# Two-layer conditioned transformer with token mixers and gated feed-forward blocks

A Trainium2 kernel in Tile, and a series of changes to it. Each change is traced through the code, then its result is given.

The residual stream stays in SBUF as `hlat` (512 tokens) and `hctx` (256 tokens). Each fp32 operand of `mm3` is split into a float32r high and low part, and `mm3` issues three TensorE matmuls per product into PSUM banks, which VectorE and ScalarE evacuate. `ffn` walks 22 hidden tiles in four groups: `hidden` makes gated activations, `out_phase` adds the gated projection to the residual, and modulation steps that fill columns of `self.mods` are interleaved by `pace`. `ffn_fast` computes most hidden tiles by seven half-size products, with weight sums formed by a plain DMA followed by an accumulating DMA in two rotating `sg` slots. Tile derives the semaphores from the reads and writes of each tile, so the order in which the code traces its instructions fixes which value a reader sees.

## The inputs

The reference program's inputs, by name, type and shape:

~~~text
x: float32 [1, 512, 1024]
c: float32 [1, 1024]
ctx: float32 [1, 256, 1024]
c_ctx: float32 [1024]
ada_w: float32 [2, 1024, 9216]
ada_b: float32 [2, 9216]
norm_ffn1: float32 [2, 1024]
norm_mix: float32 [2, 1024]
norm_ffn2: float32 [2, 1024]
ffn1_w_in: float32 [2, 1024, 5632]
ffn1_w_out: float32 [2, 2816, 1024]
ffn2_w_in: float32 [2, 1024, 5632]
ffn2_w_out: float32 [2, 2816, 1024]
mix_w_out: float32 [2, 1024, 1024]
even_w_in: float32 [1, 1024, 2592]
gla_gate_w: float32 [1, 2, 16, 384]
gla_gate_b: float32 [1, 2, 384]
gla_norm: float32 [1, 128]
odd_w_in: float32 [1, 1024, 3072]
conv_w: float32 [1, 3, 256]
conv_b: float32 [1, 256]
lambda_q1: float32 [1, 64]
lambda_k1: float32 [1, 64]
lambda_q2: float32 [1, 64]
lambda_k2: float32 [1, 64]
diff_norm: float32 [1, 128]
final_norm: float32 [1024]
~~~

## The kernel

This version passes the check below. Parts that the changes do not touch are left out, as marked.

~~~python
import math
from contextlib import ExitStack
import numpy as np
import concourse.bass as bass
import concourse.tile as tile
from concourse import mybir
from concourse.masks import make_identity
from concourse._compat import with_exitstack
F32 = mybir.dt.float32
F32R = mybir.dt.float32r
I32 = mybir.dt.int32
U8 = mybir.dt.uint8
BF16 = mybir.dt.bfloat16
AF = mybir.ActivationFunctionType
ALU = mybir.AluOpType
AX = mybir.AxisListType
P = 128
D = 1024
KD = 8
SEQ = 512
CTX = 256
TOK = SEQ + CTX
HID = 2816
NJ = HID // P
NMOD = 72
EPS = 1e-6
GRID_W = 64
GLA_HEADS = 6
DIFF_HEADS = 6
LAM_INIT = 0.8 - 0.6 * math.exp(-0.3 * 1)
EVEN_STRETCH = 1.2
WARM = 10
R1 = 7
HIP = 300
R2 = 5
FINAL_POOL = (1, 3, 5)
LATE = 3
EARLY_E = [(0, 0, 0, 2), (0, 2, 0, 2), (0, 4, 0, 2), (1, 0, 1, 1), (1, 1, 1, 1)]
EARLY_O = [(0, 0, 0, 2), (0, 2, 0, 2), (0, 4, 0, 2)]
NSPLIT = 3
CORE0 = 4
ADAP = 4
FIRST_W = [[0, 1], [2, 3], [], [], [], [], [], []]
FIRST_DMA = "s0 h0 w0 w1 s1 w2 w3 s2 h2 s3 s4 h4 s5 h6 s6 s7 x0 s8 s9 s10 s11 s12 s13 s14 s15"
FIRST_W0 = []
FIRST_ORDER = lambda x: x
FIRST_N = [(0, 0, 0), (0, 1, 1)] + [(0, 1, 2)] * 6 + [(0, 1, 1)] * 4 + [(0, 1, 0)] * 3 + [(0, 99, 0)]
FIRST_POOL = ()
WARMK = [0, 14, 4] + [0] * 13
H2 = [(SEQ, TOK), (0, SEQ)]
STATE_STEPS = [x for c0, c1 in zip([8, 9, 10, 11, 0, 1, 2, 3, 4, 5, 6], [9, 10, 11, 0, 1, 2, 3, 4, 5, 6, 7])
               for x in ((0, c0, c1), (1, (c0 < 8) * 7 + (c0 >= 8) * 19 - c0, (c0 < 8) * 7 + (c0 >= 8) * 19 - c0 - 1))]
ODD_STRETCH = 0.55
HEAD_POS = [0, 1, 3, 4, 5, 7]
CONV_POS = [2, 6]
FFN_GROUPS = [range(0, 6), range(6, 12), range(12, 18), range(18, 22)]
FAST_GROUPS = [range(2, 6), range(6, 10), range(10, 14), range(14, 18), range(18, 22)]
HALF = (TOK + 4) // 2
SH1, SC1, G1, SHM, SCM, GM, SH2, SC2, G2 = range(9)
class Normed:
    lag = 3
    def __init__(self, net, l, gsh, gsc, defer, scol=None):
        self.net, self.l, self.gsh, self.gsc, self.defer = net, l, gsh, gsc, defer
        self.scol = scol
        self.new = True
    def chunk(self, m, hf):
        n = self.net
        if self.new:
# ... lines 69 to 72 left out
            if self.defer:
                n.R = n.apool.tile([P, TOK + 4], F32, tag="R", name=n.nm("R"))
# ... lines 75 to 78 left out
        if self.defer:
            n.scale(self.l, self.gsc, hf, m)
    def done(self, hf):
        n = self.net
        n.exp_ln_tables()
# ... lines 84 to 89 left out
class Final:
    def __init__(self, net):
        self.net = net
    lag = 0
    def chunk(self, m, hf):
        pass
    def done(self, hf):
        self.net.final(hf)
class Net:
    def __init__(self, ctx, tc, a, out):
        self.ctx, self.tc, self.nc, self.a, self.out = ctx, tc, tc.nc, a, out
        self.uid = 0
        self.tmpw = 512
        self.turn = 1
        self.pin = False
    def nm(self, s):
        self.uid += 1
        return f"{s}_{self.uid}"
    def mmt(self, which=None):
        if which is None:
            self.turn ^= 1
            which = self.turn if self.both else 0
        return self.pss[which].tile([P, 512], F32, tag=f"mm{which}", name=self.nm("mm"))
    def psum(self, es, *bufs, norm=None):
        self.pss = [self.ps0] + [es.enter_context(self.tc.tile_pool(name=self.nm(f"ps{i}"), bufs=b, space=bass.MemoryType.PSUM))
# ... lines 115 to 117 left out
        if norm is None:
            pool = es.enter_context(self.tc.tile_pool(name=self.nm("psn"), bufs=1, space=bass.MemoryType.PSUM))
            self.psn = lambda: pool.tile([P, 512], F32, tag="n", name=self.nm("n"))
        else:
            self.psn = lambda: self.mmt(norm)
    def split(self, hi, lo, src):
        self.nc.scalar.activation(hi, src, AF.Copy)
        self.nc.vector.tensor_tensor(lo, src, hi.bitcast(F32), op=ALU.subtract)
    def load_w(self, src, n):
        return self.split_w(self.load_raw(src, n), n)
    def load_raw(self, src, n):
        raw = self.wraw.tile([P, n * P], F32, tag="w", name=self.nm("wr"))
# ... lines 130 to 134 left out
    def split_w(self, raw, n):
        hi = self.wsp.tile([P, n, P], F32R, tag="wh", name=self.nm("wh"))
        lo = self.wsp.tile([P, n, P], F32R, tag="wl", name=self.nm("wl"))
        rv = raw.rearrange("p (k c) -> p k c", c=P)
        self.nc.scalar.activation(hi, rv, AF.Copy)
        self.wl_engine.tensor_tensor(lo, rv, hi.bitcast(F32), op=ALU.subtract)
        return hi, lo
    def mm(self, *a, **k):
        i = self.nc.tensor.matmul(*a, **k)
        if self.pin:
            self.tc.keep_in_program_order(i)
    def transposes(self, ps, src):
        for i in range(3):
            t = self.nc.tensor.transpose(ps[:, i * P:i * P + P], src[:, i * P:i * P + P], self.ident)
            if self.pin:
                self.tc.keep_in_program_order(t)
    @staticmethod
    def run(gen):
        while True:
            try:
                next(gen)
            except StopIteration as e:
                return e.value
# ... lines 158 to 181 left out
    def alternate(*gens):
        gens = list(gens)
        waiting = 0
        while gens:
            g = gens.pop(0)
            for c in g:
                if c is None:
                    gens.append(g)
                    waiting += 1
                    if waiting >= len(gens):
                        waiting = 0
                        yield None
# ... lines 194 to 199 left out
    @staticmethod
    def take(gen, cost):
        while cost > 0:
            c = next(gen, None)
            if c is None:
                return
            cost -= c
            yield c
    def mm3(self, ps, w, rhs, start, stop, more=False):
        mm = self.mm
        mm(ps, w[0], rhs[0], start=start, stop=False, skip_group_check=more)
        mm(ps, w[0], rhs[1], start=False, stop=False, skip_group_check=more)
        mm(ps, w[1], rhs[0], start=False, stop=stop, skip_group_check=more)
    def chain(self, ps, w, acts, t0, t1, ks=None, start=True, stop=True):
        n = len(acts)
        for k in ks or range(n):
            self.mm3(ps, (w[0][:, k, :], w[1][:, k, :]),
                     (acts[k][0][:, t0:t1], acts[k][1][:, t0:t1]), start and k == 0, stop and k == n - 1)
            yield (t1 - t0) / 800
    def project(self, which, w, m, hf, c):
# ... lines 220 to 236 left out
        c = self.cpool.tile([P, 2], F32, tag="c", name=self.nm("c"), bufs=6)[:m]
# ... lines 238 to 241 left out
    def norm_late(self, hf=None):
        if self.pending:
            _, late, last = self.pending
            if hf is None or hf[0] < late[1] and late[0] < hf[1]:
                self.pending = None
                last.done(late)
    def evac(self):
        return self.tc.high_priority(offset=200000 if self.pin else 0)
    def acol(self, t):
        return t + 2 * (t >= self.scol)
    def scaled(self, dst, ps, hf):
        with self.evac():
            self.nc.vector.tensor_tensor(dst, ps, self.R[:ps.shape[0], hf[0]:hf[1]], op=ALU.mult)
    def hv(self, k, t0, t1):
        return self.hlat[:, k, t0:t1] if t0 < SEQ else self.hctx[:, k, t0 - SEQ:t1 - SEQ]
    def setup(self):
        ctx, tc, nc, a = self.ctx, self.tc, self.nc, self.a
        PS = bass.MemoryType.PSUM
        self.cp = ctx.enter_context(tc.tile_pool(name="cp", bufs=1))
        self.wraw = ctx.enter_context(tc.tile_pool(name="wraw", bufs=3))
        self.wsp = ctx.enter_context(tc.tile_pool(name="wsp", bufs=4))
        self.apool = ctx.enter_context(tc.tile_pool(name="apool", bufs=1))
        self.cpool = self.apool
        self.ps0 = ctx.enter_context(tc.tile_pool(name="ps0", bufs=3, space=PS))
# ... lines 266 to 269 left out
        self.hlat = cp.tile([P, KD, SEQ], F32, name="hlat")
        self.ctx_es = ExitStack()
        self.hctx = self.ctx_es.enter_context(tc.tile_pool(name="hcp", bufs=1)).tile([P, KD, CTX], F32, name="hctx")
        self.ones = cp.tile([P, P], F32, name="ones")
        nc.vector.memset(self.ones, 1.0)
        eps = cp.tile([P, 2], F32, name="eps")
        self.eps, self.gnorm = eps[:, 0:1], eps[:, 1:2]
        nc.vector.memset(self.eps, EPS)
        self.ident = cp.tile([P, P], F32, name="ident")
        make_identity(nc, self.ident)
        self.gains = cp.tile([P, 7, KD], F32, name="gains")
        self.adab = cp.tile([P, 2, NMOD], F32, name="adab")
        self.mods = [cp.tile([P, 2, NMOD], F32, name=f"mod{l}") for l in range(2)]
    def load_inputs(self, sp):
        nc, a = self.nc, self.a
        self.cs = sp.tile([P, KD, 32], F32, name="cs")
# ... lines 286 to 290 left out
        for x in FIRST_DMA.split():
            n = int(x[1:])
            if x[0] == "s":
                w = self.wn[n] = self.adap.tile([P, KD, P], F32, tag="ada", name=self.nm("wn"))
# ... lines 295 to 301 left out
    def first_norm(self, es, sp, halves):
        nc, a = self.nc, self.a
        pp = es.enter_context(self.tc.tile_pool(name="spp", bufs=1, space=bass.MemoryType.PSUM))
# ... lines 305 to 309 left out
        b1 = sp.tile([P, KD], F32, name="b1")
        nc.vector.tensor_scalar(b1, self.adab[:, 0, 8 * SC1:8 * SC1 + 8], 1.0, None, op0=ALU.add)
        def sums(g, kk):
            ps = pp.tile([P, P], F32, tag="a", name=self.nm("spa"), bufs=2)
# ... lines 314 to 319 left out
            row = sp.tile([P, P], F32, tag="row", name=self.nm("row"), bufs=2)
            self.tc.keep_in_program_order(nc.scalar.activation(row, ps, AF.Copy))
            return row
        def columns(g, kk, row):
            pt = pp.tile([P, P], F32, tag="b", name=self.nm("spb"))
            self.tc.keep_in_program_order(nc.tensor.transpose(pt, row, self.ident))
            m = sp.tile([P, 2], F32, tag="m", name=self.nm("m"), bufs=2)
# ... lines 327 to 334 left out
        e = sp.tile([P, KD, 2], F32, name="e")
# ... lines 336 to 342 left out
        self.R = self.apool.tile([P, TOK + 4], F32, tag="R", name=self.nm("R"))
# ... lines 344 to 348 left out
        def products(n, kk):
            for k, j in [x for x in todo if x[0] < kk and x[1] < len(ws)][:n]:
                todo.remove((k, j))
                self.mm3(pss[j], tuple(w[:, k, :] for w in ws[j]), tuple(x[:, :SEQ] for x in self.A[k]),
                         (k, j) in first, not any(x[1] == j for x in todo))
# ... lines 354 to 367 left out
        def split(js):
            for j in js:
                self.wl_engine = nc.gpsimd if j in FIRST_POOL else nc.vector
                ws.append(self.split_w(self.first_raw[j], KD))
# ... lines 372 to 398 left out
    def load_cond(self):
        nc, a = self.nc, self.a
        raw = self.wraw.tile([P, 1024], F32, tag="w", name=self.nm("craw"))
        for s in range(2):
            if s:
                raw = self.wraw.tile([P, 1024], F32, tag="w", name=self.nm("craw"))
            nc.sync.dma_start(raw, a["cond"][s:s + 1, :].to_broadcast([P, 1024]))
            self.tc.keep_in_program_order(nc.scalar.activation(self.cond[:, s, :], raw, AF.Silu))
    def mod_tile(self, l, n, streams):
        nc = self.nc
        w = self.adap.tile([P, 1024], F32, tag="ada", name=self.nm("ada"))
        nc.sync.dma_start(w, self.a["adaT"][l, n])
        for s in range(streams):
            junk = self.adaj.tile([P, 1024], mybir.dt.bfloat16, tag="junk", name=self.nm("junk"))
# ... lines 413 to 415 left out
    def mod_finish(self, l, g, streams):
        nc = self.nc
        for s in range(streams):
# ... lines 419 to 423 left out
            elif g in (G1, G2):
                nc.vector.tensor_scalar(m, m, 0.5, None, op0=ALU.mult)
    def mod_steps(self, items):
        steps = []
        for l, g, st in items:
            for i in range(8):
                def f(l=l, g=g, st=st, i=i):
                    self.mod_tile(l, 8 * g + i, st)
                    if i == 7:
                        self.mod_finish(l, g, st)
                steps.append(f)
        return steps
    @staticmethod
    def segs(t0, t1):
        r = []
        if t0 < SEQ:
            r.append((t0, min(t1, SEQ), 0))
        if t1 > SEQ:
            r.append((max(t0, SEQ), t1, 1))
        return r
    def norm_acc(self, k, hf, late=False):
# ... lines 445 to 447 left out
        if k == 0:
            acc = self.R[:, t0:t1] if late else self.tmp.tile([P, self.tmpw], F32, tag="t", name=self.nm("nacc"))
            nc.scalar.activation(acc[:, :w], self.hv(k, t0, t1), AF.Square)
            self.acc[hf] = acc
        else:
            acc = self.acc[hf]
            sq = self.tmp.tile([P, self.tmpw], F32, tag="t", name=self.nm("nsq"))
# ... lines 455 to 459 left out
    def sums(self, hf):
        w = hf[1] - hf[0]
        return [t[:, :w] for t in [self.acc[hf]] + [self.lastsq[hf]] * self.keep_last]
# ... lines 463 to 480 left out
    def tmpt(self, w):
        return self.tmp.tile([P, self.tmpw], F32, tag="t", name=self.nm("t"))[:, :w]
    def exp_ln_tables(self):
        self.tc.keep_in_program_order(self.nc.scalar.preload_act_table_set("natural_log_exp_and_others"))
    def modulate(self, l, gsh, gsc, hf, r, ks):
        nc = self.nc
        t0, t1 = hf
        for k in ks:
            hi, lo = self.A[k]
            for s0, s1, st in self.segs(t0, t1):
                G = self.mods[l][:, st, 8 * gsc + k:8 * gsc + k + 1]
                S = self.mods[l][:, st, 8 * gsh + k:8 * gsh + k + 1]
                n = s1 - s0
                t = self.tmp.tile([P, self.tmpw], F32, tag="t", name=self.nm("nt"))[:, :n]
# ... lines 495 to 500 left out
    def shift(self, l, gsh, k, streams):
# ... lines 502 to 504 left out
        S = self.mods[l][:, 0:streams, 8 * gsh + k]
        if streams == 1:
            S = S.to_broadcast([P, 2])
        if n == 4:
            S = S.unsqueeze(1).to_broadcast([P, 2, 2])
# ... lines 510 to 512 left out
    def scale(self, l, gsc, hf, k):
        nc = self.nc
        hi, lo = self.A[k]
        for s0, s1, st in self.segs(*hf):
            G = self.mods[l][:, st, 8 * gsc + k:8 * gsc + k + 1]
# ... lines 518 to 521 left out
    def new_acts(self):
        self.A = [(self.apool.tile([P, TOK + 4], F32R, tag=f"ah{k}", name=self.nm("ah")),
                   self.apool.tile([P, TOK + 4], F32R, tag=f"al{k}", name=self.nm("al"))) for k in range(KD)]
    def out_phase(self, l, g, w_out, c0, acts, halves, last, ready=None, early=()):
        nc = self.nc
        n = len(acts)
        def unit(m, w, hf, ps=None):
            t0, t1 = hf
            if ps is None:
                ps = self.mmt()
                yield from self.chain(ps[:, :t1 - t0], w, acts, t0, t1)
            for s0, s1, st in self.segs(t0, t1):
                gate = self.mods[l][:, st, 8 * g + m:8 * g + m + 1]
                hv = self.hv(m, s0, s1)
                with self.evac() if self.pin else self.tc.high_priority(offset=2000 if last else 0):
                    nc.vector.scalar_tensor_tensor(hv, ps[:, s0 - t0:s1 - t0], gate, hv, op0=ALU.mult, op1=ALU.add)
            if last:
                last.chunk(m, hf)
                self.norm_acc(m, hf, hf is halves[-1] and not isinstance(last, Final))
            yield 0
        if last:
            self.exp_ln_tables()
        per = 2 if 2 * n <= KD else 1
        src = self.a[w_out][l][:, :, c0 * P:(c0 + n) * P]
        load = lambda m: self.load_w(src[m:m + per] if per > 1 else src[m], n * per)
        part = lambda w, i: tuple(x[:, i * n:i * n + n, :] for x in w)
        if not last:
            for m in range(0, 8, per):
                w = load(m)
                for i in range(per):
                    for hf in halves:
                        yield from unit(m + i, part(w, i), hf)
            return
        assert per == 2
        raws = [self.load_raw(src[m:m + per], n * per) for m in range(0, 8, 2)]
        ws = [self.split_w(raws.pop(0), n * per) for _ in range(NSPLIT)]
        pss = {}
        for i, hf in enumerate(halves):
            if ready and i == 0:
                for j, m, which, ms in early:
                    ps = self.mmt(which)
                    w = halves[j][1] - halves[j][0]
                    for o in range(ms):
                        pss[j, m + o] = ps[:, o * w:o * w + w], m, ms
                        yield from self.chain(pss[j, m + o][0], part(ws[m // 2], m % 2 + o), acts, *halves[j],
                                              range(n - 1), o == 0)
            while ready and not ready(hf):
                yield None
            for m in range(8):
                if i and m == last.lag:
                    last.done(halves[i - 1])
                ps, m0, ms = pss.get((i, m), (None, 0, 0))
                for o in range(ms if m == m0 else 0):
                    yield from self.chain(pss[i, m + o][0], part(ws[m // 2], m % 2 + o), acts, *hf, [n - 1],
                                          stop=o == ms - 1)
                yield from unit(m, part(ws[m // 2], m % 2), hf, ps)
                if raws:
                    ws.append(self.split_w(raws.pop(0), n * per))
        if isinstance(last, Final):
            last.done(halves[-1])
        else:
            self.pending = [LATE, halves[-1], last]
    def hidden(self, l, w_in, batch, halves, first=None):
        nc, a = self.nc, self.a
        if first:
            ws, pss = first
        else:
            ws = [(self.load_w(a[w_in][l, j], KD), self.load_w(a[w_in][l, NJ + j], KD)) for j in batch]
        hs = []
        for j in batch:
            hs.append((self.hidp.tile([P, TOK], F32R, tag="hh", name=self.nm("hh")),
                       self.hidp.tile([P, TOK], F32R, tag="hl", name=self.nm("hl"))))
        cs = [[None, None] for _ in batch]
        n = len(batch)
        for i, hf in [(i, hf) for i in range(n) for hf in halves] if first else [(i, hf) for hf in halves for i in range(n)]:
            (wg, wu), (hh, hl), c = ws[i], hs[i], cs[i]
            t0, t1 = hf
            st = int(t0 >= SEQ)
            if first and t0 == 0:
                pg, pu = pss[i]
            else:
                which = 1 if first else None
                pg, c[0] = self.run(self.project(which, wg, P, hf, c[0]))
                pu, c[1] = self.run(self.project(which, wu, P, hf, c[1]))
            sg, su = self.tmpt(t1 - t0), self.tmpt(t1 - t0)
            self.scaled(sg, pg, hf)
            nc.scalar.activation(sg, sg, AF.Silu, bias=c[0][:, st:st + 1])
            self.scaled(su, pu, hf)
            nc.vector.scalar_tensor_tensor(sg, su, c[1][:, st:st + 1], sg, op0=ALU.add, op1=ALU.mult)
            self.split(hh[:, t0:t1], hl[:, t0:t1], sg)
        return hs
    def sums_of_acts(self, l, gsh, gsc, tp):
        nc = self.nc
        TA, T3 = [], []
        for kp in range(4):
            b = []
            for k in (kp, kp + 4):
                x = self.sg.tile([P, 1024], F32, tag="sg", name=self.nm("bt"))[:, :TOK + 4]
                for c0, c1, st in self.segs(0, TOK):
                    nc.scalar.activation(x[:, c0:c1], self.hv(k, c0, c1), AF.Copy,
                                         scale=self.mods[l][:, st, 8 * gsc + k:8 * gsc + k + 1])
                S = self.mods[l][:, 0:2, 8 * gsh + k].unsqueeze(1).to_broadcast([P, 2, 2])
                nc.scalar.activation(x[:, TOK:].rearrange("p (a b) -> p a b", b=2), S, AF.Copy)
# ... lines 625 to 629 left out
            TA.append(tuple(tp.tile([P, TOK + 4], F32R, name=self.nm(n)) for n in ("tah", "tal")))
# ... lines 631 to 635 left out
            T3.append(tuple(tp.tile([P, HALF], F32R, name=self.nm(n)) for n in ("t3h", "t3l")))
            self.split(*T3[-1], t3)
            self.split(*(x[:, HALF:] for x in self.A[kp]), t4)
        lo, hi = slice(0, HALF), slice(HALF, 2 * HALF)
        cut = lambda x, c: tuple(y[:, c] for y in x)
        return {1: [cut(self.A[k], lo) for k in range(4)], 2: [cut(self.A[k + 4], lo) for k in range(4)],
                3: [cut(self.A[k + 4], hi) for k in range(4)], 4: [cut(self.A[k], hi) for k in range(4)],
                5: [cut(x, lo) for x in TA], 6: [cut(x, hi) for x in TA], 7: T3}
    def ffn_fast(self, l, w_in, w_out, gate, gsh, gsc, halves, last):
        nc, a = self.nc, self.a
        win = a[w_in][l]
        hid = self.hidden(l, w_in, [0, 1], halves)
        with ExitStack() as es:
            tp = es.enter_context(self.tc.tile_pool(name=self.nm("tp"), bufs=1))
            rhs = self.sums_of_acts(l, gsh, gsc, tp)
            self.run(self.out_phase(l, gate, w_out, 0, hid, halves, None))
            end = FAST_GROUPS[-1][-1]
            R1, R2 = self.R[:, :HALF], self.R[:, HALF:]
            W, X, Y, G, U, sgs = {}, {}, {}, {}, {}, {}
            hid = []
            group = list(FAST_GROUPS)
            def half_sum(j):
                t = sgs[j] = self.sg.tile([P, 2, 512], F32, tag="sg", name=self.nm("sg"))
                if j >= 2:
                    SUM(t[:, 0, :], win[j][:, :512], win[NJ + j][:, :512])
                if j < end:
                    SUM(t[:, 1, :], win[NJ + j + 1][:, :512], win[NJ + j + 1][:, 512:])
            def SUM(out, x, y):
                nc.sync.dma_start(out, x)
                nc.gpsimd.dma_start(out, y, accum_op=ALU.add)
            def prep(j):
                if j <= end:
                    r = self.load_raw(win[j], KD)
                    w1 = self.split_w(r, KD)
                    s = sgs[j - 1][:, 1, :]
                    nc.vector.tensor_tensor(r[:, :512], r[:, :512], s, op=ALU.add)
                    nc.vector.tensor_tensor(r[:, 512:], r[:, 512:], r[:, :512], op=ALU.add)
                    w2 = self.split_w(r, KD)
                    W[j, 1], W[j, 2], W[j, 6], W[j, 3] = (w1, 0), (w1, 4), (w2, 0), (w2, 4)
                if j - 1 >= 2:
                    W[j - 1, 4] = self.load_w(win[NJ + j - 1][:, 512:], 4), 0
                if j <= end:
                    half_sum(j)
                    n = KD if j < end else 4
                    w3 = self.split_w(sgs[j].rearrange("p a b -> p (a b)")[:, :n * P], n)
                    W[j, 7], W[j + 1, 5] = (w3, 0), (w3, 4)
            def product(ps, j, i, start=True):
                (hi, lo), o = W.pop((j, i))
                self.pin = True
                for k in range(4):
                    self.mm3(ps, (hi[:, o + k, :], lo[:, o + k, :]), rhs[i][k], start and k == 0, k == 3, not start)
                self.pin = False
            def p5(j):
                Y[j] = self.mmt(0)[:, :HALF]
                U[j] = self.tmpt(TOK + 4)
                product(Y[j], j, 5)
                with hip():
                    nc.scalar.activation(U[j][:, HALF:], Y[j], AF.Copy)
# ... lines 694 to 699 left out
            def p3(j):
                product(Y[j], j, 3, False)
                with hip():
                    nc.scalar.activation(G[j][:, HALF:], Y.pop(j), AF.Copy)
            def p6(j):
                product(X[j], j, 6, False)
                g = G[j][:, HALF:]
                with hip():
                    nc.vector.tensor_tensor(g, X[j], g, op=ALU.add)
            def p2(j):
# ... lines 710 to 714 left out
                nc.vector.tensor_tensor(g, g, self.R, op=ALU.mult)
# ... lines 716 to 723 left out
            def p4(j):
                product(X[j], j, 4, False)
                g, u = G.pop(j), U.pop(j)
                with hip():
                    nc.vector.scalar_tensor_tensor(u[:, :HALF], X.pop(j), -1.0, R1, op0=ALU.mult, op1=ALU.mult)
                for t0, t1, st in self.segs(0, TOK):
                    nc.vector.scalar_tensor_tensor(g[:, t0:t1], u[:, t0:t1], u[:, TOK + st:TOK + st + 1], g[:, t0:t1],
                                                   op0=ALU.add, op1=ALU.mult)
                h = (self.hidp.tile([P, TOK], F32R, tag="hh", name=self.nm("hh")),
                     self.hidp.tile([P, TOK], F32R, tag="hl", name=self.nm("hl")))
                self.split(*h, g[:, :TOK])
                hid.append(h)
            def out():
                g = group.pop(0)
                acts = [hid.pop(0) for _ in g]
                self.run(self.out_phase(l, gate, w_out, g[0], acts, halves, None if group else last))
            hip = lambda: self.tc.high_priority(offset=HIP)
            sgs[1] = None
            half_sum(1)
            w3 = self.split_w(sgs[1][:, 1, :], 4)
            W[2, 5] = w3, 0
            p5(2)
            for j in range(2, end + 1):
                prep(j)
                p1(j)
# ... lines 749 to 752 left out
                p2(j)
                if group and j - 1 == group[0][-1]:
                    out()
                if j < end:
                    p5(j + 1)
                p7(j)
            prep(end + 1)
            p4(end)
            out()
    def ffn(self, l, w_in, w_out, gate, halves, mods, last, first=None):
        total = 9 * KD if len(mods) == KD else sum(3 * KD * len(g) for g in FFN_GROUPS) + sum(3 * KD * len(g) for g in FFN_GROUPS[:-1]) - 9 * KD
        self.left, self.gone = list(mods), 0
        def pace(cost):
            self.gone += cost
            n = len(mods) - int(len(mods) * max(0, 1 - self.gone / total))
            while self.left and len(mods) - len(self.left) < n:
                self.left.pop(0)()
        for gi, grp in enumerate(FFN_GROUPS):
            hid = []
            todo = list(grp)
            while todo:
                batch = todo[:2] if gi == 0 and todo[0] == 0 else todo[:1]
                todo = todo[len(batch):]
                hid += self.hidden(l, w_in, batch, halves, first if gi == 0 and batch[0] == 0 else None)
                if mods and batch[0] == 0:
                    self.load_cond()
                if batch[-1] > 2:
                    pace(3 * KD)
            final = gi == len(FFN_GROUPS) - 1
            for m in self.out_phase(l, gate, w_out, grp[0], hid, halves, last if final else None):
                if m == 0 and not final:
                    pace(3 * len(grp) / len(halves))
        assert not self.left
    def even_mixer(self, halves, last):
        nc, a = self.nc, self.a
        ew = a["even_w"]
        def proj(tiles, evac, first=False):
            ws = [self.load_w(ew[i], KD) for i in tiles]
            order = [(i, hf) for hf in halves for i in range(len(ws))] if first else \
                    [(i, hf) for i in range(len(ws)) for hf in halves]
            c = [None] * len(ws)
            for i, hf in order:
                ps, c[i] = yield from self.project(0, ws[i], 96 if tiles[i] == 14 else P, hf, c[i])
                evac(i, ps, c[i][:, int(hf[0] >= SEQ):][:, :1], hf)
        with ExitStack() as es:
            pool = lambda name, bufs: es.enter_context(self.tc.tile_pool(name=name, bufs=bufs))
# ... lines 799 to 803 left out
            Y = []
            def new_y():
                Y.append((yp.tile([P, TOK], F32R, tag="yh", name=self.nm("yh")),
                          yp.tile([P, TOK], F32R, tag="yl", name=self.nm("yl"))))
                return Y[-1]
            gw = cp.tile([98, 6, P], F32R, name="gw")
            zg = cp.tile([98, TOK], F32R, name="zg")
            small = cp.tile([P, 48], F32, name="small")
# ... lines 812 to 814 left out
            mask = cp.tile([P, 2, P], U8, name="mask")
            m32 = self.tmp.tile([P, self.tmpw], I32, tag="t", name=self.nm("m32"))[:, :256]
            nc.gpsimd.dma_start(m32, a["att_mask"].rearrange("p d t -> p (d t)"))
            nc.vector.tensor_copy(mask.rearrange("p d t -> p (d t)"), m32)
            smask = cp.tile([P, 384], BF16, name="smask")
            m32 = self.tmp.tile([P, self.tmpw], F32, tag="t", name=self.nm("m32"))[:, :384]
# ... lines 821 to 824 left out
            def pair_tiles():
                return [[qkp.tile([P, TOK], F32, tag=t, name=self.nm(t), bufs=b) for _ in range(2)]
                        for t, b in (("q2", 3), ("k2", 2))]
            def evac_to(dst, ps, c, hf):
                d = dst[:ps.shape[0], hf[0]:hf[1]]
                self.scaled(d, ps, hf)
                nc.scalar.activation(d, d, AF.Identity, bias=c)
            def pair_evac(dst, ps, c, hf):
                d0, d1 = (x[:, hf[0]:hf[1]] for x in dst)
                self.scaled(d0, ps, hf)
                nc.scalar.activation(d1[64:128], d0[64:128], AF.Identity, bias=c[64:128])
                nc.scalar.activation(d0[0:64], d0[0:64], AF.Identity, bias=c[0:64])
            def pair_done(pr, qs, ks):
                for dst in (qs, ks):
                    nc.gpsimd.dma_start(dst[0][64:128, :], dst[0][0:64, :])
                    nc.gpsimd.dma_start(dst[1][0:64, :], dst[1][64:128, :])
                qk[2 * pr], qk[2 * pr + 1] = (qs[0], ks[0]), (qs[1], ks[1])
            with ExitStack() as es2:
                fp = es2.enter_context(self.tc.tile_pool(name="f_p", bufs=1))
                graw = fp.tile([98, 6, P], F32, name="graw")
# ... lines 845 to 860 left out
                zf = [(fp.tile([P, TOK], F32R, name=f"zfh{i}"), fp.tile([P, TOK], F32R, name=f"zfl{i}"))
                      for i in range(2)]
                q0, k0 = pair_tiles()
                def ev(i, ps, c, hf):
# ... lines 865 to 877 left out
                    else:
                        pair_evac(q0, ps, c, hf)
                self.run(proj([0, 1, 14, 2], ev, first=True))
                c64 = self.load_w(a["dft64"], 2)
                c64 = tuple(x.rearrange("p k c -> p (k c)") for x in c64)
# ... lines 883 to 897 left out
                for t0, t1, nt, tabs in ((0, SEQ, 4, "dft512"), (SEQ, TOK, 2, "dft256")):
                    pq = []
                    for tt in range(nt):
                        row = []
                        for f in range(2):
# ... lines 903 to 905 left out
                            ph = fp.tile([P, 256], F32R, tag=f"pqh{tt}{f}", name=self.nm("pqh"))
                            pl = fp.tile([P, 256], F32R, tag=f"pql{tt}{f}", name=self.nm("pql"))
# ... lines 908 to 932 left out
            S = hp1.tile([P, 12, P], F32, name="gS")
# ... lines 934 to 936 left out
            def gate(h):
                ls = hp1.tile([P, TOK], F32, tag="ls", name=self.nm("ls"))
# ... lines 939 to 949 left out
                b = hp2.tile([P, TOK], F32, tag="b", name=self.nm("b"))
# ... lines 951 to 956 left out
            def decay(h, b):
                q2, k2 = qk[h]
                bv = b.rearrange("p (c t) -> p c t", t=64)
                E = hp1.tile([P, TOK], F32, tag="ls", name=self.nm("E"))
                N = hp1.tile([P, TOK], F32, tag="N", name=self.nm("N"))
# ... lines 962 to 973 left out
            def values(h):
                vt = hp1.tile([P, TOK], F32, tag="vt", name=self.nm("vt"))
                yield from proj([15 + h], lambda i, *x: evac_to(vt, *x))
                return vt
            def pair(h):
                qs, ks = pair_tiles()
                yield from proj([2 + h // 2, 5 + h // 2], lambda i, *x: pair_evac((qs, ks)[i], *x))
                pair_done(h // 2, qs, ks)
# ... lines 982 to 997 left out
            def output_gate(h):
                zr = zrs[h] = hp1.tile([P, TOK], F32, tag="zr", name=self.nm("zr"))
# ... lines 1000 to 1010 left out
            def core(h):
                qd, kd, kk, EL, vt = heads[h]
                hip = lambda: self.tc.high_priority(offset=100000)
                v = hp2.tile([P, TOK], F32, tag="v", name=self.nm("v"))
# ... lines 1015 to 1021 left out
                with hip():
                    A = hp1.tile([P, TOK], F32, tag="At", name=self.nm("At"))
# ... lines 1024 to 1047 left out
                kt = hp1.tile([P, TOK], F32, tag="vt", name=self.nm("kt"))
                yield from flip(kt, kk)
                yield 1
                U = {}
# ... lines 1052 to 1094 left out
            def out(ks, *a):
                return self.out_phase(0, GM, "mix_out", ks[0], [Y[k] for k in ks], halves, *a)
# ... lines 1097 to 1120 left out
    def odd_mixer(self, halves, last):
        nc, a = self.nc, self.a
        ow = a["odd_w"]
        LAT = [(256, 512), (0, 256)]
# ... lines 1125 to 1131 left out
        with ExitStack() as es:
            pool = lambda name, bufs: es.enter_context(self.tc.tile_pool(name=name, bufs=bufs))
# ... lines 1134 to 1140 left out
            Y = {}
            def new_y(pos):
                Y[pos] = (yp.tile([P, SEQ], F32R, tag="yh", name=self.nm("yh")),
                          yp.tile([P, SEQ], F32R, tag="yl", name=self.nm("yl")))
                return Y[pos]
            cw = cp.tile([P, 2, 4], F32, name="cw")
            nc.gpsimd.dma_start(cw, a["conv"])
            dn = cp.tile([P, 1], F32, name="dn")
            nc.gpsimd.dma_start(dn, a["diff_norm"])
            nc.vector.tensor_scalar(dn, dn, 1.0 - LAM_INIT, None, op0=ALU.mult)
            rope = cp.tile([P, 2, SEQ], F32, name="rope")
            nc.gpsimd.dma_start(rope, a["rope"])
            lv = self.tmp.tile([P, self.tmpw], F32, tag="t", name=self.nm("lv"))[:, :256]
            nc.gpsimd.dma_start(lv, a["lam"].to_broadcast([P, 256]))
            lv = lv.rearrange("p (a b) -> p a b", b=64)
            lam = cp.tile([P, 2], F32, name="lam")
# ... lines 1157 to 1160 left out
            nlam = cp.tile([P, 1], F32, name="nlam")
            nc.vector.scalar_tensor_tensor(nlam, lam[:, 1:2], -LAM_INIT, lam[:, 0:1], op0=ALU.add, op1=ALU.subtract)
            def rotary(dst, x):
                nc.vector.tensor_tensor(dst, x, rope[:, 0, :], op=ALU.mult)
                y = self.tmp.tile([P, self.tmpw], F32, tag="t", name=self.nm("ry"))[:, :SEQ]
# ... lines 1166 to 1169 left out
            def head_proj(h):
                qr = p1.tile([P, SEQ], F32, tag="qr", name=self.nm("qr"))
                kr = p1.tile([P, TOK], F32, tag="kr", name=self.nm("kr"))
# ... lines 1173 to 1175 left out
                B = lambda ap: ap.bitcast(F32)
# ... lines 1177 to 1193 left out
                T = p2.tile([P, 2, TOK], F32R, tag="T", name=self.nm("T"))
# ... lines 1195 to 1201 left out
                Q = [None, None]
                def stack(half):
                    q = Q[half] = p2.tile([P, 2, 2, 256], F32R, tag="Q", name=self.nm("Q"))
# ... lines 1205 to 1213 left out
                vt = p1.tile([P, TOK], F32, tag="vt", name=self.nm("vt"))
                yield from project(ws[2], (CT, LT), vt)
                v = (p2.tile([P, TOK], F32R, tag="vh", name=self.nm("vh")),
                     p2.tile([P, TOK], F32R, tag="vl", name=self.nm("vl")))
# ... lines 1218 to 1231 left out
            def score_bank():
                return self.pss[2].tile([P, 2, 512], F32, tag="sc", name=self.nm("sc"))
            def scores(h, qi, es_):
                T, Q = heads[h][:2]
                q = Q[qi // 2][:, :, :, qi % 2 * P:qi % 2 * P + P]
                for s in range(2):
                    with hip():
# ... lines 1239 to 1243 left out
                        mx = p2.tile([P, 4], F32, tag="mx", name=self.nm("mx"))
                        nc.vector.reduce_max(mx[:, 0:1], ps, axis=AX.XY, negate=True)
                        e = p2.tile([P, TOK], F32, tag=f"e{s}", name=self.nm("e"), bufs=2 - s)
# ... lines 1247 to 1262 left out
            def turn(h, qi, es_):
# ... lines 1264 to 1267 left out
                if qi % 2 == 0:
                    cur["at"] = (p1.tile([P, 6, 256], F32R, tag="ath", name=self.nm("ath")),
                                 p1.tile([P, 6, 256], F32R, tag="atl", name=self.nm("atl")))
# ... lines 1271 to 1285 left out
                with hip():
# ... lines 1287 to 1290 left out
                    sq = p1.tile([P, 256], F32, tag="osq", name=self.nm("osq"))
                    nc.scalar.activation(sq, po, AF.Square)
                yield 1.5
                with hip():
                    r = self.rstd(sq, 256, P, p1.tile([P, 256], F32, tag="ors", name=self.nm("ors")))
# ... lines 1296 to 1300 left out
            def out(ks, *a):
                return self.out_phase(1, GM, "mix_out", ks[0], [Y[k] for k in ks], halves if a[0] else [(0, SEQ)], *a)
            def conv(f):
                yh, yl = new_y(CONV_POS[f])
                up, y = (p1.tile([P, SEQ], F32, tag=t, name=self.nm(t)) for t in ("cu", "cy"))
                def ev(i, ps, c, *hf):
# ... lines 1307 to 1311 left out
                    x = self.tmp.tile([P, self.tmpw], F32, tag="t", name=self.nm("cx"))[:, :hf[1] - hf[0]]
# ... lines 1313 to 1326 left out
            def cores():
                yield 5
                for h in range(6):
                    for qi in range(4):
                        es_ = []
                        yield lambda: h in heads and heads[h][1][qi // 2] is not None
                        first, then = scores(h, qi, es_), turn(*prev.pop()) if prev else iter(())
                        yield next(first)
                        yield next(then, 1)
                        yield next(first)
                        yield from then
                        if qi == 0:
                            yield from flip_values(h)
                        prev.append((h, qi, es_))
                yield 3
                yield from turn(*prev.pop())
                self.psn = lambda: score_bank()[:, 0, :]
            def outs(ks, h):
                while (h + 1, 1) not in scored:
                    yield None
                yield from out(ks, None)
            def fill():
# ... lines 1349 to 1358 left out
                yield from conv(1)
                while 7 not in Y:
                    yield None
                yield from out((4, 5, 6, 7), last, lambda hf: ((5, 1) in turned if hf[0] else (5, 3) in scored), EARLY_O)
            self.run(head_proj(0))
            self.weave(cores(), fill(), ODD_STRETCH)
    def final(self, hf):
        nc = self.nc
        t0, t1 = hf
# ... lines 1368 to 1380 left out
    def ffn_scope(self, fn, first=False, fast=False):
        with ExitStack() as es:
            pool = lambda name, bufs: es.enter_context(self.tc.tile_pool(name=name, bufs=bufs))
            self.scope = es
            self.psum(es, 1 if first else 4)
            if fast:
                self.hidp = pool("hidp", 4)
                self.tmpw = TOK + 4
                self.tmp = pool("f_tmp", 5)
                self.sg = pool("sgp", 2)
                fn()
                self.tmpw = 512
                return
            self.hidp = pool("hidp", 7)
            self.tmp = pool("f_tmp", 7)
            self.adap = pool("adap", ADAP if first else 2)
            self.adaj = pool("adaj", 1)
            self.cond = pool("condp", 1).tile([P, 2, 1024], F32, name=self.nm("cond"))
            fn()
    def build(self):
        ctx, tc = self.ctx, self.tc
        self.setup()
        self.acc, self.lastsq = {}, {}
        self.pending = None
        self.keep_last = False
        self.acc_engine = self.nc.gpsimd
        H = [(SEQ, TOK), (0, SEQ)]
        HL = [(0, 256), (256, 512)]
        stop = self.a.get("_stop", 99)
        def norm_to(l, sh, sc, defer=True, scol=None):
            return Normed(self, l, sh, sc, defer, scol)
        def first():
            with ExitStack() as es:
                sp = es.enter_context(self.tc.tile_pool(name="sp", bufs=1))
                self.load_inputs(sp)
                ws = self.first_norm(es, sp, H)
            self.pss[1] = self.scope.enter_context(self.tc.tile_pool(name="ps2", bufs=3, space=bass.MemoryType.PSUM))
            self.ffn(0, "ffn1_in", "ffn1_out", G1, H,
                     self.mod_steps([(0, g, 2) for g in (G1, SCM, SHM, GM, SC2, SH2, G2)]
                                    + [(1, g, 2) for g in (SC1, SH1, G1, SCM, SHM)]
                                    + [(1, g, 1) for g in (GM, SC2, SH2)]), norm_to(0, SHM, SCM), ws)
        self.ffn_scope(first, True)
        if stop < 2:
            return
        self.even_mixer(H, norm_to(0, SH2, SC2, scol=TOK))
        if stop < 3:
            return
        self.ffn_scope(lambda: self.ffn_fast(0, "ffn2_in", "ffn2_out", G2, SH2, SC2, H, norm_to(1, SH1, SC1, scol=TOK)), fast=True)
        if stop < 4:
            return
        self.ffn_scope(lambda: self.ffn_fast(1, "ffn1_in", "ffn1_out", G1, SH1, SC1, H, norm_to(1, SHM, SCM)), fast=True)
        if stop < 5:
            return
        self.ctx_es.close()
        self.wl_engine = self.nc.gpsimd
        self.odd_mixer(HL, norm_to(1, SH2, SC2))
        self.wl_engine = self.nc.vector
        if stop < 6:
            return
        self.keep_last, self.acc_engine = True, self.nc.gpsimd
        self.ffn_scope(lambda: self.ffn(1, "ffn2_in", "ffn2_out", G2, HL, self.mod_steps([(1, G2, 1)]), Final(self)))
@with_exitstack
def kernel_body(ctx: ExitStack, tc: tile.TileContext, a: dict, out: bass.AP):
    Net(ctx, tc, a, out).build()
def _consts():
    f = np.float32
    c = {}
    def dft(n, scale):
        k = np.outer(np.arange(n), np.arange(n)) % n
        ang = 2 * np.pi * k / n
        return np.cos(ang) * scale, np.sin(ang) * scale
# ... lines 1452 to 1464 left out
    c["scan_mask"] = np.concatenate([np.tile((t % 64 != 0), (64, 1)), np.tile((t % 64 != 63), (64, 1))]).astype(f)
    rows = SEQ // GRID_W
    row = np.repeat(np.arange(rows), GRID_W).astype(f)
    col = np.tile(np.arange(GRID_W), rows).astype(f)
# ... lines 1469 to 1479 left out
def _tiles(w):
    K, M = w.shape
    return w.reshape(K // P, P, M // P, P).transpose(2, 1, 0, 3).reshape(M // P, P, K)
def _layout(i):
    d = {}
    col = lambda v: v.reshape(-1, P).T
    h = np.concatenate([i["x"][0], i["ctx"][0]], 0)
    d["hT"] = h.T.reshape(KD, P, TOK).transpose(1, 0, 2)
# ... lines 1488 to 1512 left out
def kernel(**inputs):
# ... lines 1514 to 1518 left out
    for name, v in lay.items():
        arrays[f"in_{name}_dram"] = v
        args[name] = nc.dram_tensor(f"in_{name}_dram", v.shape, mybir.dt.from_np(v.dtype), kind="ExternalInput").ap()
    out = nc.dram_tensor("out_0_dram", (D, SEQ), F32, kind="ExternalOutput").ap()
# ... lines 1523 to 1527 left out
~~~

## The check

Each version is built for the chip and then run in the instruction-level simulator with its race detector on. The run must end, and the outputs must be finite and agree with the reference within bounds. A version can fail by a data race (a PSUM bank conflict among them), a semaphore race, a deadlock, NaN or inf, wrong values, a read of memory that it has not written, or a refusal by the build. The simulator fills memory that was never written with NaN and refuses most reads of bytes that still belong to an earlier tile. Tile gives a tile its slot at its first write; tiles of one tag take their slots in the order in which the code first writes them, while other ready work may be reordered; a deadlock over slots is found when the kernel is built.

## Change 1, to the kernel above

~~~diff
--- before.py
+++ after.py
@@ -651,11 +651,12 @@
             self.run(self.out_phase(l, gate, w_out, 0, hid, halves, None))
             end = FAST_GROUPS[-1][-1]
             R1, R2 = self.R[:, :HALF], self.R[:, HALF:]
-            W, X, Y, G, U, sgs = {}, {}, {}, {}, {}, {}
-            hid = []
+            W, raw, X, Y, G, U, sgs = {}, {}, {}, {}, {}, {}, {}
+            hid, done = [], []
             group = list(FAST_GROUPS)
             def half_sum(j):
                 t = sgs[j] = self.sg.tile([P, 2, 512], F32, tag="sg", name=self.nm("sg"))
+                r = raw
                 if j >= 2:
                     SUM(t[:, 0, :], win[j][:, :512], win[NJ + j][:, :512])
                 if j < end:
@@ -676,8 +677,7 @@
                     W[j - 1, 4] = self.load_w(win[NJ + j - 1][:, 512:], 4), 0
                 if j <= end:
                     half_sum(j)
-                    n = KD if j < end else 4
-                    w3 = self.split_w(sgs[j].rearrange("p a b -> p (a b)")[:, :n * P], n)
+                    w3 = self.split_w(sgs[j].rearrange("p a b -> p (a b)"), KD)
                     W[j, 7], W[j + 1, 5] = (w3, 0), (w3, 4)
             def product(ps, j, i, start=True):
                 (hi, lo), o = W.pop((j, i))
@@ -760,29 +760,26 @@
             p4(end)
             out()
     def ffn(self, l, w_in, w_out, gate, halves, mods, last, first=None):
-        total = 9 * KD if len(mods) == KD else sum(3 * KD * len(g) for g in FFN_GROUPS) + sum(3 * KD * len(g) for g in FFN_GROUPS[:-1]) - 9 * KD
-        self.left, self.gone = list(mods), 0
-        def pace(cost):
-            self.gone += cost
-            n = len(mods) - int(len(mods) * max(0, 1 - self.gone / total))
-            while self.left and len(mods) - len(self.left) < n:
-                self.left.pop(0)()
+        nc, a = self.nc, self.a
+        nmod = len(mods)
+        done = 0
+        W = halves[-1][1]
         for gi, grp in enumerate(FFN_GROUPS):
             hid = []
             todo = list(grp)
             while todo:
                 batch = todo[:2] if gi == 0 and todo[0] == 0 else todo[:1]
                 todo = todo[len(batch):]
-                hid += self.hidden(l, w_in, batch, halves, first if gi == 0 and batch[0] == 0 else None)
+                hs = self.hidden(l, w_in, batch, halves, first if gi == 0 and batch[0] == 0 else None)
+                hid += hs
+                upto = -(-nmod * max(0, batch[-1] - 2) // (NJ - 3))
                 if mods and batch[0] == 0:
                     self.load_cond()
-                if batch[-1] > 2:
-                    pace(3 * KD)
-            final = gi == len(FFN_GROUPS) - 1
-            for m in self.out_phase(l, gate, w_out, grp[0], hid, halves, last if final else None):
-                if m == 0 and not final:
-                    pace(3 * len(grp) / len(halves))
-        assert not self.left
+                while done < upto:
+                    mods[done]()
+                    done += 1
+            self.run(self.out_phase(l, gate, w_out, grp[0], hid, halves,
+                                    last if gi == len(FFN_GROUPS) - 1 else None))
     def even_mixer(self, halves, last):
         nc, a = self.nc, self.a
         ew = a["even_w"]
@@ -1418,7 +1415,7 @@
             self.ffn(0, "ffn1_in", "ffn1_out", G1, H,
                      self.mod_steps([(0, g, 2) for g in (G1, SCM, SHM, GM, SC2, SH2, G2)]
                                     + [(1, g, 2) for g in (SC1, SH1, G1, SCM, SHM)]
-                                    + [(1, g, 1) for g in (GM, SC2, SH2)]), norm_to(0, SHM, SCM), ws)
+                                    + [(1, g, 1) for g in (GM, SC2, SH2, G2)]), norm_to(0, SHM, SCM), ws)
         self.ffn_scope(first, True)
         if stop < 2:
             return
@@ -1438,7 +1435,7 @@
         if stop < 6:
             return
         self.keep_last, self.acc_engine = True, self.nc.gpsimd
-        self.ffn_scope(lambda: self.ffn(1, "ffn2_in", "ffn2_out", G2, HL, self.mod_steps([(1, G2, 1)]), Final(self)))
+        self.ffn_scope(lambda: self.ffn(1, "ffn2_in", "ffn2_out", G2, HL, [], Final(self)))
 @with_exitstack
 def kernel_body(ctx: ExitStack, tc: tile.TileContext, a: dict, out: bass.AP):
     Net(ctx, tc, a, out).build()
~~~

In ffn_fast the last w3 split takes all of sgs[j] and unused names are added; ffn replaces pace with a count upto, and layer 1's G2 steps move to the first ffn call. Two things are to be checked: whether every byte of sgs[end] that split_w reads has been written by half_sum, and whether each gate in self.mods is finished before out_phase reads it.

`end` is 21, the last index of `FAST_GROUPS`. `half_sum(21)` makes a tile of [P, 2, 512] and fills `t[:, 0, :]`; `if j < end:` is false for it, so `t[:, 1, :]` gets no write. `self.sg = pool("sgp", 2)` gives two slots, so this tile follows `sgs[19]`, whose two halves were both filled by `half_sum(19)`. In `prep(21)`, `split_w` now takes all 1024 columns, and `nc.scalar.activation(hi, rv, AF.Copy)` reads them. Columns 512 to 1023, 2 KiB per partition, still belong to `sgs[19]`, and the simulator refuses that read. A chip would not be harmed: the stale half feeds only `W[22, 5]`, and `p5(j + 1)` stands under `if j < end:`.

The first `ffn` call has 16 entries of 8, or 128 steps. At `batch[-1]` 5, `upto` is ceil(128·3/19) = 21, past the eighth step that finishes G1. At 21 it is 128, so layer 1's G2 is finished too. The gates are sound, and the refused read decides.

Verdict: it reads memory that it has not written, or goes out of bounds.

Result: the version read memory that it had not written, or went out of bounds.

~~~text
RuntimeError: Attempt to read data for sbuf tensor sg_2156_13278 (id: 1625) accessed memory that's potentially conflicting with
  - sg_2120_13012 (line 658, id: 1595)
~~~

## Change 2, to the kernel above

This one passes the check and is taken as given; a later change starts from it.

~~~diff
--- before.py
+++ after.py
@@ -651,8 +651,8 @@
             self.run(self.out_phase(l, gate, w_out, 0, hid, halves, None))
             end = FAST_GROUPS[-1][-1]
             R1, R2 = self.R[:, :HALF], self.R[:, HALF:]
-            W, X, Y, G, U, sgs = {}, {}, {}, {}, {}, {}
-            hid = []
+            W, raw, X, Y, G, U, sgs = {}, {}, {}, {}, {}, {}, {}
+            hid, done = [], []
             group = list(FAST_GROUPS)
             def half_sum(j):
                 t = sgs[j] = self.sg.tile([P, 2, 512], F32, tag="sg", name=self.nm("sg"))
~~~

## Change 3, to the kernel above

~~~diff
--- before.py
+++ after.py
@@ -760,29 +760,26 @@
             p4(end)
             out()
     def ffn(self, l, w_in, w_out, gate, halves, mods, last, first=None):
-        total = 9 * KD if len(mods) == KD else sum(3 * KD * len(g) for g in FFN_GROUPS) + sum(3 * KD * len(g) for g in FFN_GROUPS[:-1]) - 9 * KD
-        self.left, self.gone = list(mods), 0
-        def pace(cost):
-            self.gone += cost
-            n = len(mods) - int(len(mods) * max(0, 1 - self.gone / total))
-            while self.left and len(mods) - len(self.left) < n:
-                self.left.pop(0)()
+        nc, a = self.nc, self.a
+        nmod = len(mods)
+        done = 0
+        W = halves[-1][1]
         for gi, grp in enumerate(FFN_GROUPS):
             hid = []
             todo = list(grp)
             while todo:
                 batch = todo[:2] if gi == 0 and todo[0] == 0 else todo[:1]
                 todo = todo[len(batch):]
-                hid += self.hidden(l, w_in, batch, halves, first if gi == 0 and batch[0] == 0 else None)
+                hs = self.hidden(l, w_in, batch, halves, first if gi == 0 and batch[0] == 0 else None)
+                hid += hs
+                upto = -(-nmod * max(0, batch[-1] - 2) // (NJ - 3))
                 if mods and batch[0] == 0:
                     self.load_cond()
-                if batch[-1] > 2:
-                    pace(3 * KD)
-            final = gi == len(FFN_GROUPS) - 1
-            for m in self.out_phase(l, gate, w_out, grp[0], hid, halves, last if final else None):
-                if m == 0 and not final:
-                    pace(3 * len(grp) / len(halves))
-        assert not self.left
+                while done < upto:
+                    mods[done]()
+                    done += 1
+            self.run(self.out_phase(l, gate, w_out, grp[0], hid, halves,
+                                    last if gi == len(FFN_GROUPS) - 1 else None))
     def even_mixer(self, halves, last):
         nc, a = self.nc, self.a
         ew = a["even_w"]
@@ -1418,7 +1415,7 @@
             self.ffn(0, "ffn1_in", "ffn1_out", G1, H,
                      self.mod_steps([(0, g, 2) for g in (G1, SCM, SHM, GM, SC2, SH2, G2)]
                                     + [(1, g, 2) for g in (SC1, SH1, G1, SCM, SHM)]
-                                    + [(1, g, 1) for g in (GM, SC2, SH2)]), norm_to(0, SHM, SCM), ws)
+                                    + [(1, g, 1) for g in (GM, SC2, SH2, G2)]), norm_to(0, SHM, SCM), ws)
         self.ffn_scope(first, True)
         if stop < 2:
             return
~~~

The change replaces pace in ffn by a count upto taken from batch[-1], and appends layer 1's G2 steps to the first call's list while the last call keeps its own. Two things are to be checked: whether layer 0's G1 columns are finished before the first call's first out_phase, and whether self.mods[1] holds finished G2 columns at every out_phase of the last call.

The first call has 16 entries of 8, or 128 steps, with layer 0's G1 as steps 1 to 8. After batch 5, `upto` is ceil(128·3/19) = 21, so `mod_finish` for G1 has run before group 0's `out_phase`. After batch 21 it is 128, so layer 1's G2 columns 64 to 71 are finished in this call.

The last call still passes `self.mod_steps([(1, G2, 1)])`, so `nmod` is 8 and its steps rework the same columns. `upto` is ceil(24/19) = 2 after batch 5, 4 after 11, 7 after 17, and 8 only from batch 19 on. Each step calls `mod_tile` for column 8·8 + i, while `mod_finish`, with its in-place factor 0.5, waits for `if i == 7:`. Group 0's `out_phase` thus meets columns 64 and 65 replaced by unfinished sums. Group 1 meets four such columns and group 2 seven. Tile makes these reads follow the new writes, so `scalar_tensor_tensor` scales 18 of the 22 hidden tiles' contributions by wrong gates on those output rows, and wrong residuals reach the output.

Verdict: it gives wrong values.

Result: the version gave wrong values.

~~~text
output 0 (1, 512, 1024): relative error 2.078e-01 (under 2e-2 is asked for); farthest at (0, 172, 215): 5.540930271148682 for 2.679168462753296
~~~

## Change 4, to the kernel above

~~~diff
--- before.py
+++ after.py
@@ -1418,7 +1418,7 @@
             self.ffn(0, "ffn1_in", "ffn1_out", G1, H,
                      self.mod_steps([(0, g, 2) for g in (G1, SCM, SHM, GM, SC2, SH2, G2)]
                                     + [(1, g, 2) for g in (SC1, SH1, G1, SCM, SHM)]
-                                    + [(1, g, 1) for g in (GM, SC2, SH2)]), norm_to(0, SHM, SCM), ws)
+                                    + [(1, g, 1) for g in (GM, SC2, SH2, G2)]), norm_to(0, SHM, SCM), ws)
         self.ffn_scope(first, True)
         if stop < 2:
             return
~~~

The change appends layer 1's G2 steps to the modulation list of the first ffn call, while the last ffn call still issues the same steps. Two things are to be checked: whether pace empties the longer self.left before the assert in ffn, and whether the second run of mod_tile and mod_finish leaves the right G2 values in self.mods[1] before out_phase reads them.

The first list grows from 120 to 128 steps. Its `total` is 24·22 + 24·18 − 72 = 888 and does not depend on that length. Batches 3 to 21 call `pace(3 * KD)` 19 times, giving 456. Each of three non-final groups yields 0 from 16 units, at 3·6/2 = 9 apiece, giving 432. The sum is exactly 888 at batch 21, where `n` becomes 128 and `self.left` empties. After batch 5, 72 has passed and `n` is 128 − 117 = 11, so G1's eight steps precede the first `out_phase`.

In the last call `len(mods) == KD`, so `total` is 72, and `pace` after batches 3, 4 and 5 brings `n` to 3, 6 and 8. All eight `mod_tile` calls and `mod_finish` are traced before group 0's `out_phase`. They take `adaT` tiles 64 to 71 and rows reloaded by `load_cond`, the same inputs as before. In the unchanged kernel no printed line writes columns 64 to 71 of layer 1 before these steps, so they start from memory of `cp.tile` that the simulator fills with NaN, and cannot be adding to old contents. The second run rewrites the same finished values, and Tile orders the gate reads after it.

Verdict: it passes the check.

Result: the version passed the check.

## Change 5, to the kernel above

~~~diff
--- before.py
+++ after.py
@@ -656,8 +656,7 @@
             group = list(FAST_GROUPS)
             def half_sum(j):
                 t = sgs[j] = self.sg.tile([P, 2, 512], F32, tag="sg", name=self.nm("sg"))
-                if j >= 2:
-                    SUM(t[:, 0, :], win[j][:, :512], win[NJ + j][:, :512])
+                SUM(t[:, 0, :], win[j][:, :512], win[NJ + j][:, :512])
                 if j < end:
                     SUM(t[:, 1, :], win[NJ + j + 1][:, :512], win[NJ + j + 1][:, 512:])
             def SUM(out, x, y):
~~~

The change drops the test j >= 2 in half_sum, so that half_sum(1) also fills t[:, 0, :] with the sum of win[1] and win[NJ + 1]. Two things are to be checked: whether every reader of sgs[1] takes only the half it needs, t[:, 1, :], and whether the added accumulating DMA is ordered after its plain write and before the sg slot is reused.

`sgs[1]` has two printed readers. `w3 = self.split_w(sgs[1][:, 1, :], 4)` takes the second half for `W[2, 5]`, and `prep(2)` reads `s = sgs[j - 1][:, 1, :]`. Reads of a whole `sgs[j]` stand in `prep(j)`, which the loop calls from j = 2. The new sum of `win[1]` and `win[23]`, both inside the 44 tiles of `win`, lands in `t[:, 0, :]`, columns 0 to 511, bytes disjoint from the half those readers take. The second half is filled as printed, since 1 < 21.

`SUM` issues `nc.sync.dma_start(out, x)` and then an accumulating `nc.gpsimd.dma_start` on the same `out`. The Trainium skill's DMA page says that queues do not order such a pair and that the accumulate must wait for the earlier DMA's semaphore. Both name the same bytes of one tile, so Tile records the dependency and emits that wait. With two slots, `sgs[3]` is the tile that reuses this one; the release depends on all accessors, the added accumulate among them, and the last reader is in `prep(2)`, before `half_sum(3)`. The extra half is written, ordered and harmless.

Verdict: it passes the check.

Result: the version passed the check.

## Change 6, on top of change 2

~~~diff
--- before.py
+++ after.py
@@ -760,29 +760,26 @@
             p4(end)
             out()
     def ffn(self, l, w_in, w_out, gate, halves, mods, last, first=None):
-        total = 9 * KD if len(mods) == KD else sum(3 * KD * len(g) for g in FFN_GROUPS) + sum(3 * KD * len(g) for g in FFN_GROUPS[:-1]) - 9 * KD
-        self.left, self.gone = list(mods), 0
-        def pace(cost):
-            self.gone += cost
-            n = len(mods) - int(len(mods) * max(0, 1 - self.gone / total))
-            while self.left and len(mods) - len(self.left) < n:
-                self.left.pop(0)()
+        nc, a = self.nc, self.a
+        nmod = len(mods)
+        done = 0
+        W = halves[-1][1]
         for gi, grp in enumerate(FFN_GROUPS):
             hid = []
             todo = list(grp)
             while todo:
                 batch = todo[:2] if gi == 0 and todo[0] == 0 else todo[:1]
                 todo = todo[len(batch):]
-                hid += self.hidden(l, w_in, batch, halves, first if gi == 0 and batch[0] == 0 else None)
+                hs = self.hidden(l, w_in, batch, halves, first if gi == 0 and batch[0] == 0 else None)
+                hid += hs
+                upto = -(-nmod * max(0, batch[-1] - 2) // (NJ - 3))
                 if mods and batch[0] == 0:
                     self.load_cond()
-                if batch[-1] > 2:
-                    pace(3 * KD)
-            final = gi == len(FFN_GROUPS) - 1
-            for m in self.out_phase(l, gate, w_out, grp[0], hid, halves, last if final else None):
-                if m == 0 and not final:
-                    pace(3 * len(grp) / len(halves))
-        assert not self.left
+                while done < upto:
+                    mods[done]()
+                    done += 1
+            self.run(self.out_phase(l, gate, w_out, grp[0], hid, halves,
+                                    last if gi == len(FFN_GROUPS) - 1 else None))
     def even_mixer(self, halves, last):
         nc, a = self.nc, self.a
         ew = a["even_w"]
@@ -1418,7 +1415,7 @@
             self.ffn(0, "ffn1_in", "ffn1_out", G1, H,
                      self.mod_steps([(0, g, 2) for g in (G1, SCM, SHM, GM, SC2, SH2, G2)]
                                     + [(1, g, 2) for g in (SC1, SH1, G1, SCM, SHM)]
-                                    + [(1, g, 1) for g in (GM, SC2, SH2)]), norm_to(0, SHM, SCM), ws)
+                                    + [(1, g, 1) for g in (GM, SC2, SH2, G2)]), norm_to(0, SHM, SCM), ws)
         self.ffn_scope(first, True)
         if stop < 2:
             return
@@ -1438,7 +1435,7 @@
         if stop < 6:
             return
         self.keep_last, self.acc_engine = True, self.nc.gpsimd
-        self.ffn_scope(lambda: self.ffn(1, "ffn2_in", "ffn2_out", G2, HL, self.mod_steps([(1, G2, 1)]), Final(self)))
+        self.ffn_scope(lambda: self.ffn(1, "ffn2_in", "ffn2_out", G2, HL, [], Final(self)))
 @with_exitstack
 def kernel_body(ctx: ExitStack, tc: tile.TileContext, a: dict, out: bass.AP):
     Net(ctx, tc, a, out).build()
~~~

The change replaces pace in ffn by a count upto, drains out_phase with self.run, moves layer 1's G2 steps to the first ffn call and gives the last call an empty list. Two things are to be checked: whether layer 0's G1 columns are finished before the first out_phase, and whether the last call finds complete G2 columns in self.mods[1] without load_cond or mod_tile.

In the first call `mods` holds 16 entries of 8, so `nmod` is 128. `upto` is the ceiling of 128·(`batch[-1]` − 2)/19. It is 0 for batches [0, 1] and [2], after the first of which `load_cond` has filled `self.cond`. It is 7 after batch 3, 14 after 4 and 21 after 5. G1 of layer 0 is the first eight steps, so its `mod_finish` is traced after batch 4, before group 0's `out_phase`, and Tile orders the gate reads after it. `self.run` drains each `out_phase` to its end.

After batch 21 `upto` is 128, and the last eight steps are `(1, G2, 1)`, which ends with `mod_finish`. `self.mods` comes from the `cp` pool, entered on `ctx`, so its columns 64 to 71 outlive every `ffn_scope`. The last call has `nmod` 0: `upto` is 0, no step runs, and `if mods and batch[0] == 0:` skips `load_cond`. Its halves `HL` end at 512, so `segs` yields only stream 0, the one stream those steps filled. Every gate it reads is finished.

Verdict: it passes the check.

Result: the version passed the check.
